# A change to a kernel

A Trainium2 kernel in raw Bass. Each change is traced through the code before it is run; then its result is given, and at the end why.

## The inputs

From the reference program:

~~~python
D_MODEL = 1024
BATCH = 1
SEQ = 1024
DEPTH = 1
PLE_DIM = 256
MIX_WIDTH = D_MODEL
POOL_WIDTH = MIX_WIDTH // 2
POOL_WINDOWS = (2, 4, 8, 16)
N_POOL_GROUPS = len(POOL_WINDOWS)
POOL_GROUP = POOL_WIDTH // N_POOL_GROUPS
HEAD_DIM = 64
ATTN_WIDTH = MIX_WIDTH - POOL_WIDTH
N_Q_HEADS = ATTN_WIDTH // HEAD_DIM
N_KV_HEADS = 2
GQA_GROUP = N_Q_HEADS // N_KV_HEADS
KV_WIDTH = N_KV_HEADS * HEAD_DIM
IN_WIDTH = POOL_WIDTH + ATTN_WIDTH + 2 * KV_WIDTH
WINDOW = 128
BLOCK = 128
D_FF = 4 * D_MODEL
LN_EPS = 1e-5
DEEPNORM_ALPHA = (2 * DEPTH) ** 0.25
DEEPNORM_BETA = (8 * DEPTH) ** -0.25
NEG_INF = -1e30
CHUNK = 64
N_PREV_CHUNKS = 8
BAND = (N_PREV_CHUNKS + 1) * CHUNK
H_A = 8
H_B = 8
W_A = H_A * HEAD_DIM
W_B = H_B * HEAD_DIM
W_MIX = W_A + W_B
W_IN = 3 * W_MIX
REL_CLIP = 128
SB_BLOCK = 128
D_FF_2 = 2816
CONV_WIDTH = 3
N_MOD = 6
EPS = 1e-6
_drawn_inputs = setup_inputs
def setup_inputs(seed=0):
    out = dict(first_inputs(seed))
    for name, value in second_inputs(seed + 1).items():
        if name != "x":
            out[name + "_2"] = value
    return out
def setup_inputs(seed=0):
    import zlib
    import numpy as np
    out = dict(_drawn_inputs(seed))
    spreads = {}
    factors = {'attn_sinks': 8.0, 'ln1_b': 2.676, 'b_ple_gate': 8.0, 'conv_b_2': 5.569}
    for name, (base, spread) in spreads.items():
        noise = np.random.default_rng([zlib.crc32(name.encode()), seed]).standard_normal(out[name].shape)
        drawn = base * np.exp(spread * noise) if base else spread * noise
        out[name] = __import__('jax').numpy.asarray(drawn.astype(out[name].dtype))
    for name, factor in factors.items():
        out[name] = (out[name] * factor).astype(out[name].dtype)
    return out
~~~

## The kernel

This version passes the check below. Parts that the changes do not touch are left out, as marked.

~~~python
import concourse.bass as bass
from concourse import mybir
from contextlib import ExitStack
F32 = mybir.dt.float32
F32R = mybir.dt.float32r
I32 = mybir.dt.int32
ALU = mybir.AluOpType
ACT = mybir.ActivationFunctionType
ds = bass.ds
P = 128
D = 1024
S = 1024
KT = D // P
RT = S // P
HB = 512
# ... lines 16 to 22 left out
WA = 5
# ... lines 24 to 42 left out
        rows, at = [], list(loads)
# ... lines 44 to 50 left out
        per = [at[0] - loads[0], at[1] - loads[1]]
# ... lines 52 to 58 left out
SEG = stream_table()
class Chain:
    def __init__(self, eng, sem):
        self.eng, self.sem, self.base, self.n, self.at = eng, sem, 0, 0, None
    def enter(self, i, per, first=0):
        self.base += self.n - first * per
        self.at, self.per, self.n = i, per, 0
    def leave(self, times):
        assert self.n == self.per, (self.n, self.per)
        self.base, self.at, self.n = self.base + times * self.per, None, 0
    def link(self, ins):
        ins.then_inc(self.sem, 1)
        self.n += 1
        if self.at is None:
            self.eng.wait_ge(self.sem, self.base + self.n)
        else:
            self.eng.wait_ge(self.sem, self.at * self.per + (self.base + self.n))
def build(nc, x, p, w_in, w_pool, pool_scale, attn_sinks, w_out, ln1_g, ln1_b, w_ff1, w_ff2,
# ... lines 77 to 83 left out
    with ctx:
        ctx.enter_context(nc.allow_non_contiguous_dma("per-feature vectors go to partitions"))
        def sem(name):
            return ctx.enter_context(nc.semaphore(name))
# ... lines 88 to 94 left out
        KB = 1024
        R_T = region(64 * KB)
        R_A = region(32 * KB)
        R_H = region(32 * KB)
        R_M = region(32 * KB)
        R_S = region(20 * KB)
        R_W = region(10 * KB)
        R_B = region(26 * KB + 64)
# ... lines 103 to 114 left out
        rows2 = place("rows2", [P, RT, D], F32, R_H)
# ... lines 116 to 125 left out
        att1.append(dict(att1[0], q=(place("q_hi1b", [P, S], F32R, R_H + 24 * KB),
                                     place("q_lo1b", [P, S], F32R, R_H + 28 * KB))))
        att2 = [qkv_set("2a", R_M, R_M + 8 * KB), qkv_set("2b", R_A, R_A + 8 * KB)]
# ... lines 129 to 160 left out
        sums = place("sums", [P, 2, S], F32, R_B + 8 * KB)
# ... lines 162 to 167 left out
        NA = WA * P
        prob2 = place("prob2", [P, 2, NA], F32, R_B)
# ... lines 170 to 216 left out
        rinv = small("rinv", [P, 16])
# ... lines 218 to 225 left out
        pd = ctx.enter_context(nc.psum_tensor("pd", [P, 2, 2 * HB], F32))
        pt = ctx.enter_context(nc.psum_tensor("pt", [P, 4, HB], F32))
# ... lines 228 to 232 left out
        split_hi = sem("split_hi")
        w_ready = sem("w_ready")
        tile_done = sem("tile_done")
        m_rows = sem("m_rows")
        t_free = sem("t_free")
        x_used = sem("x_used")
        m_free = sem("m_free")
        tp_done = sem("tp_done")
# ... lines 241 to 246 stand in the diff
        jb_lo = sem("jb_lo")
        loads = sem("loads")
        mid_out = sem("mid_out")
        mid_in = sem("mid_in")
        x_in = [sem("x_in0"), sem("x_in1")]
        x_back = [sem(f"x_back{r}") for r in range(RT)]
        base_consts = sem("base_consts")
        consts = sem("consts")
# ... lines 255 to 263 left out
        s_done = sem("s_done")
        nm_ready = sem("nm_ready")
# ... lines 266 to 269 left out
        pv_done = sem("pv_done")
# ... lines 271 to 283 left out
        o_done = sem("o_done")
# ... lines 285 to 344 left out
        TILE = {n: SEG[n]["tile"] for n in SEG}
# ... lines 346 to 353 left out
            n_ += k
        BSTEPS = [(hh, qt, c) for qt in range(8) for c in range(1 + (qt > 3)) for hh in range(2)]
        NB = len(BSTEPS)
        NS = 4 * NB
        def stick_step(z):
            hh, qt, c = BSTEPS[z % NB]
            nt = qt - 3 if c else min(qt + 1, 4)
            return z // NB, hh, qt, c, nt, 0 if c else qt + 1 - nt
# ... lines 362 to 367 stand in the diff
        JOBS2 = [("V", 0), ("V", 1), ("Q", 0), ("Q", 1), ("K", 0), ("K", 1), ("T", 0), ("T", 1)]
        NJ1, NJ2, NL2 = len(JOBS1), len(JOBS2), 6
        def job_plan(jobs, before, steps, total):
            work = [(e, kind, half, k) for e, (kind, half) in enumerate(jobs) if kind != "T" for k in range(KT)]
            parts = [[] for _ in range(total)]
            rest = work[before:]
            for g, w in enumerate(rest):
                parts[g * steps // len(rest)].append(w)
            for e, (kind, half) in enumerate(jobs):
# ... lines 377 to 385 stand in the diff
        def step1(g):
# ... lines 387 to 394 stand in the diff
            seg = SEG[name]
            u, slot, load, t = seg["rows"][c]
            def val(per, base):
                return base if i is None else i * per + base
            if u == "M":
                j = sum(r_[0] == "M" for r_ in seg["rows"][:c])
                hi, lo = mv_hi[:, j % 4, :], mv_lo[:, j % 4, :]
                free = (m_rows, val(8, 8 * CH[name])) if j == 0 else None
# ... lines 403 to 405 left out
            else:
                T = TILE[name] + t
                nk = 10 if name == "gate" else 8
                hi = st_hi[:, T % 2, 0:nk, :].rearrange("p k n -> p (k n)")
                lo = st_lo[:, T % 2, 0:nk, :].rearrange("p k n -> p (k n)")
                free = (tile_done, val(seg["tiles"], T - 1))
# ... lines 412 to 428 left out
        def _(sp):
# ... lines 430 to 487 left out
            def ff_units(name, i, i0):
                m, t = 0, 0 if name == "ffa" else 3
                for c, (u, slot, _, _) in enumerate(SEG[name]["rows"]):
                    room(name, None if isinstance(i, int) else i, c)
                    sp.sem_inc(loads, 1)
# ... lines 493 to 515 left out
            def in2_load(name, base, i, c):
                _, slot, _, _ = SEG[name]["rows"][c]
# ... lines 518 to 520 left out
            for i in range(SEG["in2a"]["n"]):
                for c in range(SEG["in2a"]["units"]):
                    if (i, c) == (0, 3):
                        sp.wait_ge(back_cp, KT)
# ... lines 525 to 536 left out
            def up_load(name, i, c, base, t, m):
                _, slot, _, _ = SEG[name]["rows"][c]
                room(name, i, c)
                sp.sem_inc(loads, 1)
# ... lines 541 to 566 left out
        def _(pool):
            def split(name, i, c):
# ... lines 569 to 575 left out
                if u == "M":
                    m = sum(r_[0] == "M" for r_ in seg["rows"][:c])
                    j, ch = m % 4, CH[name] + m // 4
                    if name == "out" and m == 0:
                        pool.wait_ge(s_done, 48)
                    if name == "out" and m >= 4:
                        if m == 4:
                            pool.wait_ge(pv_done, 64)
# ... lines 584 to 588 left out
                else:
                    T = TILE[name] + t
                    if name == "in2a" and (i, c) == (0, 2):
                        pool.wait_ge(tile_done, TILE["in2a"])
                        pool.wait_ge(ple_done, KT)
                    elif name in ("in2a", "in2b"):
                        w = T - TILE["in2a"] - 2
                        pool.wait_ge(jb_done, val(2 * NJ2, 4 * NJ1 + NJ2 * (w // 3) + 2 * (w % 3) + 2))
                    elif name == "in" and T >= 8:
                        pool.wait_ge(jb_done, NJ1 * (T - 7))
                    elif i is not None or T >= 2:
                        pool.wait_ge(tile_done, val(seg["tiles"], T - 1))
# ... lines 601 to 605 left out
                pool.tensor_tensor(hi.rearrange("p (k n) -> p k n", n=P), src.rearrange("p (k n) -> p k n", n=P),
                                   ones[:, :].unsqueeze(1).to_broadcast([P, nk, P]), ALU.mult).then_inc(split_hi, 1)
# ... lines 608 to 627 left out
            pool.sem_inc(base_consts, 1)
# ... lines 629 to 652 left out
        def _(pe):
            pe.wait_ge(base_consts, 1)
            def passes(out_ap, a_hi, a_lo, b_hi, b_lo, start, stop, check=False):
                pe.matmul(out_ap, a_hi, b_hi, start=start, stop=False, skip_group_check=check)
                pe.matmul(out_ap, a_hi, b_lo, start=False, stop=False, skip_group_check=check)
                return pe.matmul(out_ap, a_lo, b_hi, start=False, stop=stop, skip_group_check=check)
# ... lines 659 to 746 left out
            for half in range(2):
                for k in range(KT):
# ... lines 749 to 756 left out
                    last = passes(pd[:, 0, half * HB:(half + 1) * HB], st_hi[:, 0, k, :], st_lo[:, 0, k, :],
                                  actT_hi[:, k, half * HB:(half + 1) * HB],
                                  actT_lo[:, k, half * HB:(half + 1) * HB], k == 0, k == KT - 1, True)
            last.then_inc(tile_done, 1)
            def pool_mix(g):
# ... lines 762 to 765 left out
                for half in range(2):
                    last = passes(pt[:, half, :], pwr_hi[:, g, :], pwr_lo[:, g, :],
# ... lines 768 to 776 left out
            def product(bank, slot, half, k):
                return passes(pd[:, 0, bank * HB:(bank + 1) * HB], st_hi[:, slot, k, :], st_lo[:, slot, k, :],
                              actT_hi[:, k, half * HB:(half + 1) * HB], actT_lo[:, k, half * HB:(half + 1) * HB],
                              k == 0, k == KT - 1)
            def jobs1(j, part):
                for e, _, half, k in part:
                    if k == 0:
                        if half == 0:
                            pe.wait_ge(w_ready, 7 + j)
                        if j:
                            pe.wait_ge(jb_lo, NJ1 * j + e - 1)
                    last = product(half, j % 2, half, k)
                    if k == KT - 1:
                        last.then_inc(jb_done, 1)
            def jobs2(i, q, part):
                for e, kind, half, k in part:
# ... lines 793 to 810 stand in the diff
                if t:
                    tile(0, 0, t, 0, t)
                if t == 5:
                    pool_mix(3)
                elif 1 <= t <= 3:
                    pool_mix(t - 1)
            v_rows(5)
            pe.wait_ge(t_free, 6)
            for part in PLAN1[1]:
                jobs1(0, part)
            def nothing(s=0):
                pass
            def scores1(g):
                j, hh, qt, n = step1(g)
                (q_hi, q_lo), (k_hi, k_lo) = att1[j % 2]["q"], att1[j % 2]["k"]
                if g >= 2:
                    pe.wait_ge(nm_ready, g - 1)
                if hh == qt == 0:
                    pe.wait_ge(jb_lo, NJ1 * j + 2)
                b, k0 = slice(64 * hh, 64 * hh + 64), (qt + 1 - n) * P
                passes(pd[:, 1, g % 2 * HB:g % 2 * HB + n * P], q_hi[b, qt * P:(qt + 1) * P],
                       q_lo[b, qt * P:(qt + 1) * P], k_hi[b, k0:k0 + n * P],
                       k_lo[b, k0:k0 + n * P], True, True, True).then_inc(s_done, 1)
# ... lines 834 to 848 left out
            def outputs1(g):
                j, hh, qt, _ = step1(g)
# ... lines 851 to 855 left out
                if qt in (1, 4) and f:
                    pe.wait_ge(o_evac, 2 * f - (qt == 1))
# ... lines 858 to 879 left out
            pe.sem_inc(tile_done, 4)
            pe.sem_inc(o_done, 4)
            pe.sem_inc(o_head, 4)
            pe.sem_inc(pv_done, 64)
# ... lines 884 to 981 left out
            def back_tile(c):
                pe.wait_ge(xt_ready, c + 1 + (c == KT - 1))
# ... lines 984 to 1009 left out
            for c in range(KT - 1):
# ... lines 1011 to 1026 left out
            for half in range(2):
                if half:
                    pe.wait_ge(t_free, TILE["in2a"])
                for k in range(KT):
                    pe.wait_ge(mod_lo, 8 * half + k + 1)
                    alone("V", half, k)
                    alone("Q", half, k)
                    if (half, k) == (0, 1):
                        spread_rows(1)
            pe.wait_ge(w_ready, UN["in2a"] + 3)
            for half in range(2):
                pe.wait_ge(jb_hi, 4 * NJ1 + (3 if half else 1))
                for k in range(KT):
                    alone("K", half, k)
            for half in range(2):
                pe.wait_ge(jb_lo, 4 * NJ1 + 3 + half)
                for r in range(4):
# ... lines 1044 to 1062 stand in the diff
                    pe.wait_ge(pt_lo_s, N1 + z)
                for j in range(step2(z)[3]):
                    last = pe.transpose(ptT[:, j * P:(j + 1) * P], prob2[:, z % 2, j * P:(j + 1) * P], ident[:, :])
                last.then_inc(pt_done, 1)
            def outputs2(z):
                pair, hh, qt, n = step2(z)
# ... lines 1069 to 1079 stand in the diff
                              v[:, kt, :, hh, :], start=j == 0, stop=False, skip_group_check=True)
                    last = pe.matmul(o[:, 0:64], pT2_lo[:, z % 2, j * P:(j + 1) * P], v[:, kt, 0, hh, :],
# ... lines 1082 to 1096 stand in the diff
                if z0:
                    pe.wait_ge(b_stick, z0)
                if z0 % NB == 0:
                    pe.wait_ge(jb_lo, 4 * NJ1 + NL2 * (4 + pair) + 4)
                k0 = kt0 * P
                o = [pd[:, 1, hh * HB:hh * HB + nt * P] for hh in range(2)]
                for n, (q, k) in enumerate(((q_hi, k_hi), (q_hi, k_lo), (q_lo, k_hi))):
                    for hh in range(2):
                        b = slice(64 * hh, 64 * hh + 64)
                        last = pe.matmul(o[hh], q[b, qt * P:(qt + 1) * P], k[b, k0:k0 + nt * P], start=n == 0,
                                         stop=n == 2 and c == 1, skip_group_check=True)
                        if n == 2 and c == 1:
                            last.then_inc(b_s, 1)
                if c == 0:
                    for hh in range(2):
                        pe.matmul(o[hh][:, (nt - 1) * P:nt * P], ident_r[:, :], drop_r[:, :], start=False, stop=True,
                                  skip_group_check=True).then_inc(b_s, 1)
# ... lines 1114 to 1122 left out
            def outputs3(z):
                pair, hh, qt, c, nt, kt0 = stick_step(z)
                v = att2[pair % 2]["v"]
                if z % NB == 0:
                    pe.wait_ge(jb_lo, 4 * NJ1 + NL2 * (5 + pair))
                    if pair == 0:
                        pe.wait_ge(o_done, 8)
                if qt % 4 == c == 0 and half_of(z) >= 2:
# ... lines 1131 to 1163 left out
            def beside3(s):
                if s == 72:
                    pe.wait_ge(jb_lo, 4 * NJ1 + NL2 * 8)
# ... lines 1167 to 1199 left out
            pe.sem_inc(m_rows, 8)
            pe.sem_inc(tile_done, 24)
# ... lines 1202 to 1248 left out
        def _(act):
# ... lines 1250 to 1272 left out
            def to_actT(nk, k0=0):
                def f(b):
                    half, kt = b // nk, b % nk
                    return actT_hi[:, k0 + kt, half * HB:(half + 1) * HB]
                return f
            def tile_out(i, per, t, buf, func=ACT.Copy, **kw):
# ... lines 1279 to 1281 left out
                act.activation(buf[:, t % 2, :], pd[:, t % 2, :], func, **kw).then_inc(t_free, 1)
# ... lines 1283 to 1290 left out
                                   scale=pscale[:, t - 1:t]).then_inc(pool_out, 1)
            tile_out(0, 0, 5, evac_att)
            def stick_weight_hi(ends, q):
                for e, kind, half in ends:
                    u = next_unit(q, e) if kind != "T" and half else None
                    if u is not None:
                        hi, _, src, landed, _ = stick_unit(u)
                        act.wait_ge(*landed)
# ... lines 1299 to 1308 stand in the diff
                    elif kind == "T":
                        act.activation(kv["v"][:, 4 * half:4 * half + 4, 0, :, :],
                                       src.rearrange("p (r h c) -> p r h c", h=2, c=64), ACT.Copy).then_inc(jb_hi, 1)
                    elif kind == "Q":
                        act.activation(kv["q"][0][:, cols], src, ACT.Copy, scale=QSCALE).then_inc(jb_hi, 1)
                    else:
                        act.activation(kv["k"][0][:, cols], src, ACT.Copy).then_inc(jb_hi, 1)
            def value_hi(j):
                act.wait_ge(o_evac, 4 * j + 4)
                act.activation(actT_hi[:, 4 + j, :], o1T[:, j, :], ACT.Copy).then_inc(oc_hi, 1)
            def beside1(j, s):
                if j < 3:
                    job_hi(0, NJ1 * (j + 1), att1[(j + 1) % 2], ended(PLAN1[1][s]), None)
                elif s < 8 and s % 2 == 0:
                    if s == 0:
                        act.wait_ge(jb_done, 4 * NJ1)
                    act.activation(actT_hi[:, s // 2, :], ypool[:, s // 2, :], ACT.Copy).then_inc(yp_hi, 1)
                elif s in (8, 10, 12):
                    value_hi((s - 8) // 2)
            def exps1(g):
                n, s = step1(g)[3] * P, g % 16
                act.wait_ge(nm_ready, g + 1)
# ... lines 1331 to 1334 left out
            def parts1(g):
                qt, n = step1(g)[2:]
                f = g // 8
                act.wait_ge(pt_done, g + 1)
                if f:
                    act.wait_ge(ov_done, 7 * (f - 1) + min(qt + 1, 7))
                c0 = (2 * qt + 1 - n) * P
                act.activation(pT1_hi[:, c0:c0 + n * P], pt[:, 2 + g % 2, 0:n * P], ACT.Copy)\
# ... lines 1343 to 1361 left out
            act.sem_inc(t_free, 4)
# ... lines 1363 to 1365 left out
            act.dma_start(ext.ap()[:, 0:511].unsqueeze(2), bass.AP(rel_rev.tensor, 0, [[257, 8], [0, 511], [1, 1]])).then_inc(ext_in, 16)
# ... lines 1367 to 1381 left out
            def norm_rows(name, base, cols):
                for r in range(RT):
                    std_of(base + r)
                    act.wait_ge(shift_rdy, base + r + 1)
                    act.activation(acc[:, r, :], acc[:, r, :], ACT.Identity, bias=nmx[:, r:r + 1],
                                   scale=rinv[:, r:r + 1]).then_inc(row_done, 1)
# ... lines 1388 to 1390 left out
            def weight_hi(name, i, c):
                hi, _, src, free, landed, _ = unit_of(name, i, c)
# ... lines 1393 to 1471 left out
            def last_sig(half):
# ... lines 1473 to 1478 left out
                act.activation(gate_s[:, 1, c], pd[:, 1, c], ACT.Sigmoid, bias=b_gate[:, 7:8]).then_inc(sig_half, 1)
# ... lines 1480 to 1485 left out
            def last_root(half):
                act.wait_ge(sq_rows, half + 1)
                act.activation(rms[:, 4 * half:4 * half + 4], pd[:, 0, half * HB:half * HB + 4], ACT.Sqrt,
                               bias=eps[:, 1:2], scale=1.0 / D).then_inc(rms_rows, 1)
            def mod_cols_of(n):
                half, k = n // KT, n % KT
# ... lines 1492 to 1501 left out
            act.sem_inc(t_free, 1)
# ... lines 1503 to 1506 left out
            for pair in range(2):
                act.dma_start(bias2[pair][:, :, :], bass.AP(rel_rows, 2 * pair * (P * 768) + P - 1,
                                                            [[767, P], [P * 768, 2], [1, NA]])).then_inc(bias_in[pair % 2], 16)
            back_copy(6)
            for n in range(2 * KT):
                mod_cols_of(n)
                if n == 1:
                    back_copy(7)
            act.wait_ge(mid_out, 16 * RT)
            job_hi(0, 4 * NJ1, att2[0], [(e, kind, half) for e, (kind, half) in enumerate(ALONE)], "alone", 1)
            def bias_load(pair):
# ... lines 1518 to 1524 stand in the diff
            def parts2(z):
                n = step2(z)[3] * P
                act.wait_ge(pt_done, N1 + z + 1)
# ... lines 1528 to 1544 stand in the diff
                act.wait_ge(b_s, z + 1)
                if z >= 2:
                    act.wait_ge(b_w, z - 1)
                act.activation(keep[:, z % 2, 0:n], x, ACT.Sigmoid, scale=-1.0).then_inc(b_keep, 1)
                if z >= 3:
                    act.wait_ge(b_t, z - 2)
                act.activation(stick[:, z % 3, 0:n], x, ACT.Sigmoid).then_inc(b_stick, 1)
            def turned_hi(z):
# ... lines 1553 to 1557 left out
            def rows3_of(g):
                head, hf = g // 4 * 2 + g % 2, g // 2 % 2
                return (rows2[:, 4 * hf:4 * hf + 4, HB + 64 * head:HB + 64 * head + 64],
                        pt[:, g % 2, :].rearrange("p (r c) -> p r c", c=P))
            def mixed_hi(b, bank):
                job, half, kt = TPJ["o2"] + b, b // 4 % 2, b // 8 * 4 + b % 4
                act.wait_ge(tp_done, job + 1)
                act.activation(actT_hi[:, kt, half * HB:(half + 1) * HB], bank, ACT.Copy).then_inc(tp_hi, 1)
            def mix_weight_hi(c):
                hi, _, src, free, landed, _ = unit_of("out2", None, c)
# ... lines 1568 to 1571 left out
            def beside3(s):
                if 2 <= s < 10:
                    if s > 2:
                        act.wait_ge(oa_sq, s - 2)
                    act.activation(oa_junk[:, :], rows2[:, s - 2, 0:HB], ACT.Square,
                                   accum_out=ssq[:, s - 2:s - 1]).then_inc(oa_sq, 1)
                if s == 73:
                    act.wait_ge(bc_mm, 1)
                    act.wait_ge(oa_sq, 8)
                    act.activation(mix_gate[:, :], pd[:, 0, :], ACT.Copy).then_inc(gb_rows, 1)
# ... lines 1582 to 1590 left out
            act.wait_ge(o_done, 8)
# ... lines 1592 to 1606 left out
            act.sem_inc(t_free, 24)
# ... lines 1608 to 1686 left out
        def _(dve):
# ... lines 1688 to 1703 left out
            def T(t_, nk, k0=0):
                return lambda b: t_[:, k0 + b % nk, (b // nk) * HB:(b // nk + 1) * HB]
            tp_lo_plain("x", range(16), T(actT_hi, 8), T(actT_lo, 8))
# ... lines 1707 to 1709 left out
            dve.tensor_tensor(c_act[:, :], c_act[:, :], c_col[:, :], ALU.mult).then_inc(ada_used, 2)
            for g in range(4):
# ... lines 1712 to 1721 left out
                link(dve.tensor_tensor(src[:, 0:w], src[:, 0:w], wcount[:, 0:w], ALU.mult))
                link(dve.tensor_tensor(src[:, 0:w], src[:, 0:w], u[:, 0:w], ALU.subtract))
                link(dve.scalar_tensor_tensor(out=src[:, w:S], in0=src[:, w:S], scalar=1.0 / w, in1=u[:, w:S],
                                              op0=ALU.mult, op1=ALU.subtract))
                dve.sem_inc(x_used, 1)
# ... lines 1727 to 1730 left out
            split(att1[0]["k"][0][:, :], att1[0]["k"][1][:, :], evac_att[:, 0, :], x_used)
            dve.wait_ge(v_done, 1)
            split(att1[0]["v"][:, :, 0, :, :], att1[0]["v"][:, :, 1, :, :],
                  ptT.rearrange("p (r h c) -> p r h c", h=2, c=64), x_used)
            def stick_weight_lo(ends, q):
                for e, kind, half in ends:
                    u = next_unit(q, e) if kind != "T" and half else None
                    if u is not None:
# ... lines 1739 to 1750 stand in the diff
                        dve.scalar_tensor_tensor(out=lo[:, cols], in0=src, scalar=QSCALE, in1=hi[:, cols].bitcast(F32),
                                                 op0=ALU.mult, op1=ALU.subtract).then_inc(jb_lo, 1)
                    elif kind == "K":
                        hi, lo = kv["k"]
                        dve.tensor_tensor(lo[:, cols], src, hi[:, cols].bitcast(F32), ALU.subtract).then_inc(jb_lo, 1)
                    else:
                        v = kv["v"][:, 4 * half:4 * half + 4, :, :, :]
                        dve.tensor_tensor(v[:, :, 1, :, :], src.rearrange("p (r h c) -> p r h c", h=2, c=64),
                                          v[:, :, 0, :, :].bitcast(F32), ALU.subtract).then_inc(jb_lo, 1)
# ... lines 1760 to 1763 left out
            def beside1(j, s):
                if j < 3:
                    job_lo(0, NJ1 * (j + 1), att1[(j + 1) % 2], ended(PLAN1[1][s]), None)
                elif s < 8 and s % 2 == 0:
# ... lines 1768 to 1771 left out
                elif s in (8, 10, 12):
                    value_lo((s - 8) // 2)
            def top1(g):
                j, hh, qt, n = step1(g)
                s = g % 16
                dve.wait_ge(s_done, g + 1)
# ... lines 1778 to 1780 left out
                link(dve.tensor_tensor_reduce(out=logit1[:, g % 3, 0:n * P],
                                              in0=pd[:, 1, g % 2 * HB:g % 2 * HB + n * P],
# ... lines 1783 to 1785 left out
                dve.tensor_scalar(nmx[:, s:s + 1], mx[:, s:s + 1], sink[:, j + 4 * hh:j + 4 * hh + 1], -1.0,
                                  ALU.max, ALU.mult).then_inc(nm_ready, 1)
            def scale1(g):
# ... lines 1789 to 1791 left out
                dve.tensor_scalar(prob1[:, g % RING, 0:n], prob1[:, g % RING, 0:n], rinv[:, s:s + 1], None,
                                  ALU.mult).then_inc(scaled, 1)
            def low1(g):
                qt, n = step1(g)[2:]
                dve.wait_ge(pt_hi_s, g + 1)
                c0 = (2 * qt + 1 - n) * P
                dve.tensor_tensor(pT1_lo[:, c0:c0 + n * P], pt[:, 2 + g % 2, 0:n * P],
                                  pT1_hi[:, c0:c0 + n * P].bitcast(F32), ALU.subtract).then_inc(pt_lo_s, 1)
# ... lines 1800 to 1812 left out
            dve.sem_inc(x_used, 4)
# ... lines 1814 to 1819 left out
            def shift(r, n):
                dve.wait_ge(std_done, n)
                link(dve.reciprocal(rinv[:, r:r + 1], std[:, r % 2:r % 2 + 1]))
                dve.scalar_tensor_tensor(out=nmx[:, r:r + 1], in0=mv2[:, r % 2, 0:1], scalar=-1.0,
                                         in1=rinv[:, r:r + 1], op0=ALU.mult, op1=ALU.mult).then_inc(shift_rdy, 1)
# ... lines 1825 to 1868 left out
            def weight_lo(name, i, c):
                hi, lo, src, _, _, n = unit_of(name, i, c)
                dve.wait_ge(split_hi, n)
                dve.tensor_tensor(lo, src, hi.bitcast(F32), ALU.subtract).then_inc(w_ready, 1)
            def ada_step(i, k):
# ... lines 1874 to 1882 left out
                if k == 7:
                    dve.wait_ge(ada_used, i * 8 + 10)
                    dve.sem_inc(ada_full, 1)
# ... lines 1886 to 1971 left out
            def row_diag(half):
                c = slice(4 * half, 4 * half + 4)
                dve.wait_ge(rms_rows, half + 1)
                link(dve.reciprocal(rinv[:, c], rms[:, c]))
                dve.tensor_tensor(rdiag[:, c, :], ident[:, :].unsqueeze(1).to_broadcast([P, 4, P]),
                                  rinv[:, c].unsqueeze(2).to_broadcast([P, 4, P]), ALU.mult).then_inc(rdiag_rdy, 1)
            def scale_cols(n):
                half, k = n // KT, n % KT
                dve.wait_ge(r_cast, half + 1)
                dve.tensor_tensor(scaled_T[:, n % 4, :], xT[:, k, half * HB:(half + 1) * HB], pt[:, half, :],
                                  ALU.mult).then_inc(xs_rdy, 1)
            def mod_rest(n):
                half, k = n // KT, n % KT
                c = slice(half * HB, (half + 1) * HB)
# ... lines 1986 to 1996 left out
            for n in range(1, 2 * KT + 1):
                if n < 2 * KT:
                    scale_cols(n)
                mod_rest(n - 1)
            dve.sem_inc(x_used, 8)
            job_lo(0, 4 * NJ1, att2[0], [(e, kind, half) for e, (kind, half) in enumerate(ALONE)], "alone", 1)
            def mask_bias(pair):
                dve.wait_ge(bias_in[pair % 2], 16 * (pair // 2 + 1))
                dve.memset(bias2[pair % 2][0:64, :, 576:640], -BIG)
# ... lines 2006 to 2017 stand in the diff
                dve.tensor_scalar(nmx[:, s:s + 1], mx[:, s:s + 1], -1.0, None, ALU.mult).then_inc(nm_ready, 1)
            def low2(z):
                n = step2(z)[3] * P
                dve.wait_ge(pt_hi_s, N1 + z + 1)
# ... lines 2022 to 2053 stand in the diff
                head, hf = g // 4 * 2 + g % 2, g // 2 % 2
                return (rows2[:, 4 * hf:4 * hf + 4, HB + 64 * head:HB + 64 * head + 64],
                        pt[:, g % 2, :].rearrange("p (r c) -> p r c", c=P))
            def tails(z):
                pair, hh, qt, c, nt, kt0 = stick_step(z)
                f, n, c1 = hh, nt * P, S - (qt + 1 - kt0 - nt) * P
                kept = keep[:, z % 2, 0:n][:, ::-1]
                dve.wait_ge(b_keep, z + 1)
                link(dve.tensor_tensor_scan(tail[:, f % 2, c1 - n:c1][:, ::-1], kept, kept,
                                            tail[:, f % 2, c1:c1 + 1], ALU.mult, ALU.min))
                w = stick[:, z % 3, 0:n]
                dve.wait_ge(b_stick, z + 1)
                dve.tensor_tensor(w, w, tail[:, f % 2, c1 - n + 1:c1 + 1], ALU.mult).then_inc(b_w, 1)
# ... lines 2067 to 2071 left out
            def inverse_roots(out_, sums_, width):
                n = out_.shape[1]
                v, t = rsq_v[:, 0:n], rsq_t[:, 0:n]
                link(dve.tensor_scalar(v, sums_, 1.0 / width, RMS_EPS, ALU.mult, ALU.add))
                link(dve.tensor_scalar(out_.bitcast(I32), v.bitcast(I32), -0.5, 1597463007.0, ALU.mult, ALU.add))
                for _ in range(3):
                    link(dve.tensor_tensor(t, out_, out_, ALU.mult))
                    link(dve.tensor_tensor(t, t, v, ALU.mult))
                    link(dve.tensor_scalar(t, t, -0.5, 1.5, ALU.mult, ALU.add))
                    link(dve.tensor_tensor(out_, out_, t, ALU.mult))
            def mixed_lo(b, bank):
                job, half, kt = TPJ["o2"] + b, b // 4 % 2, b // 8 * 4 + b % 4
                c = slice(half * HB, (half + 1) * HB)
                dve.wait_ge(tp_hi, job + 1)
                dve.tensor_tensor(actT_lo[:, kt, c], bank, actT_hi[:, kt, c].bitcast(F32), ALU.subtract)\
                    .then_inc(tp_lo, 1)
            def mix_weight_lo(c):
                hi, lo, src, _, _, n = unit_of("out2", None, c)
                dve.wait_ge(split_hi, n)
                dve.scalar_tensor_tensor(out=lo, in0=src, scalar=gab[:, c:c + 1], in1=hi.bitcast(F32),
                                         op0=ALU.mult, op1=ALU.subtract).then_inc(w_ready, 1)
            def first_half_sum(n):
# ... lines 2094 to 2098 left out
                dve.scalar_tensor_tensor(out=half_gated[:, h, :], in0=pd[:, 0, c], scalar=rsq_a[:, r:r + 1],
                                         in1=mix_gate[:, c], op0=ALU.mult, op1=ALU.mult).then_inc(c0_free, 1)
# ... lines 2101 to 2141 left out
            dve.sem_inc(x_used, 24)
            dve.sem_inc(m_free, 8)
# ... lines 2144 to 2148 left out
            def second_sum(r):
# ... lines 2150 to 2154 left out
                dve.scalar_tensor_tensor(out=gated1[:, :], in0=pdr(r), scalar=rsq_b[:, r:r + 1], in1=mix_gate[:, :],
                                         op0=ALU.mult, op1=ALU.mult).then_inc(m_free, 1)
# ... lines 2157 to 2191 left out
            def up_tiles(i, name, nh, first, f0, last=False):
                at = 0 if i is None else i
                per = 0 if i is None else 8
                for j in range(nh):
                    dve.wait_ge(x_used, at * per + (first + 2 * j))
                    for v in range(2):
# ... lines 2198 to 2207 left out
                        if v == 0:
                            ins.then_inc(cv_done, 1)
                            dve.wait_ge(cv_done, at * 4 + (f0 + j + 1))
                            dve.sem_inc(x_used, 1)
# ... lines 2212 to 2237 left out
            def final_row(r):
# ... lines 2239 to 2242 left out
                dve.scalar_tensor_tensor(out=evac[:, r % 2, :], in0=acc[:, r, :], scalar=rinv[:, r:r + 1],
                                         in1=row_g[:, :], op0=ALU.mult, op1=ALU.mult).then_inc(fin_rdy, 1)
            for r in range(RT):
                gated_row(r, row_b, gated2, 8 * CH["upb"] + r, lambda: dve.wait_ge(m_rows, 8 * CH["upb"] + r + 1))
                dve.wait_ge(m_free, 8 * CH["upb"] + r + 1)
                dve.sem_inc(row_done, 1)
# ... lines 2249 to 2256 left out
def kernel(**inputs):
# ... lines 2258 to 2263 left out
    for name in _INS:
# ... lines 2265 to 2269 left out
        args.append(nc.dram_tensor(f"in_{name}", a.shape, _mybir.dt.from_np(a.dtype), kind="ExternalInput").ap())
    args.append(nc.dram_tensor("out_0", (1, S, D), F32, kind="ExternalOutput").ap())
# ... lines 2272 to 2274 left out
~~~

## The check

Each version is built for the chip and then run in the instruction-level simulator with its race detector on. The run must end, and the outputs must be finite and agree with the reference within bounds. A version can fail by a data race, a semaphore race, a deadlock, NaN or inf, wrong values, a read of memory that it has not written, or a refusal by the build. The simulator fills memory that was never written with NaN and refuses most reads of bytes that still belong to an earlier tile. The race detector takes semaphore waits and drains, with what follows from them, as order. Queue order serves between TensorE's matmuls and transposes, except in the row-tile case below; on another engine it does not order a compute instruction's write after an earlier compute instruction's read, whatever the distance. It also counts as data races, when nothing orders them, two engines on one PSUM bank and 32-partition quadrant, reads included; two matmuls from different row tiles of one tiling mode into one bank and quadrant; and two Pool instructions in which different Q7 cores both read or both write the same 16 partitions, the cores being counted from each operand's start partition. A wait on an engine's compute instruction covers its earlier compute instructions. Most reads of SBUF or PSUM bytes last written under another tensor's name are refused, padding included.

## Change 1, to the kernel above

~~~diff
--- before.py
+++ after.py
@@ -241,6 +241,7 @@
         tp_hi = sem("tp_hi")
         tp_lo = sem("tp_lo")
         o_head = sem("o_head")
+        o_half = sem("o_half")
         o_rows = sem("o_rows")
         jb_done = sem("jb_done")
         jb_hi = sem("jb_hi")
@@ -362,6 +363,8 @@
         def half_of(z):
             pair, hh, qt = stick_step(z)[:3]
             return pair * 4 + qt // 4 * 2 + hh
+        def half2_ended(z):
+            return z // 16 * 4 + z % 16 // 8 * 2 + z % 2 if 0 <= z < N2 and z % 8 >= 6 else None
         def half_ended(z):
             return half_of(z) if 0 <= z < NS and stick_step(z)[2:4] in ((3, 0), (7, 1)) else None
         JOBS1 = [("Q", 0), ("Q", 1)]
@@ -377,9 +380,18 @@
                 if kind == "T":
                     parts[total - 2 + half].append((e, kind, half, KT - 1))
             return work[:before], parts
+        def pair_plan():
+            parts = [[] for _ in range(16)]
+            for e, (kind, half) in enumerate(JOBS2):
+                if kind == "T":
+                    parts[14 + half].append((e, kind, half, KT - 1))
+                else:
+                    for k in range(KT):
+                        parts[1 + 2 * e + k // 4].append((e, kind, half, k))
+            return parts
         PLAN1 = job_plan(JOBS1, 0, 11, 16)
         N1 = 64
-        PLAN_A = job_plan(JOBS2, 0, 14, 16)
+        PLAN_A = pair_plan()
         N2 = 64
         PLAN_B = job_plan(JOBS2, 0, 21, NB)
         ALONE = [("V", 0), ("Q", 0), ("V", 1), ("Q", 1), ("K", 0), ("K", 1), ("T", 0), ("T", 1)]
@@ -387,8 +399,14 @@
             j, s = g // 16, g % 16
             return j, s // 8, s % 8, min(s % 8, 1) + 1
         def step2(z):
-            qt = z % 8
-            return z // 16, z // 8 % 2, qt, min(qt, WA - 1) + 1
+            qt = z % 16 // 2
+            return z // 16, z % 2, qt, min(qt, WA - 1) + 1
+        def col2(z):
+            return 8 * (z % 2) + z % 16 // 2
+        def logits2(hh, n):
+            if n > 4:
+                return pd[:, :, :].rearrange("p a b -> p (a b)")[:, HB + hh * 896:HB + hh * 896 + n * P]
+            return pd[:, 1, hh * HB:hh * HB + n * P]
         def ended(part):
             return [(e, kind, half) for e, kind, half, k in part if k == KT - 1]
         def unit_of(name, i, c):
@@ -793,18 +811,26 @@
                     if k == 0 or kind == "T":
                         if kind != "T" and half == 0:
                             pe.wait_ge(w_ready, i * 6 + (UN["in2a"] + 3 * q + e // 2 + 1))
-                        if e in (2, 3):
+                        if q < 5:
+                            if e in (1, 2):
+                                pe.wait_ge(jb_hi, i * (2 * NJ2) + (4 * NJ1 + NJ2 * q + e))
+                            else:
+                                pe.wait_ge(jb_lo, i * (2 * NL2) + (4 * NJ1 + NL2 * q + max(e - 2, 0)))
+                        elif (q, e) == (5, 0):
+                            pe.wait_ge(jb_lo, i * (2 * NL2) + (4 * NJ1 + NL2 * q))
+                        elif e in (2, 3):
                             pe.wait_ge(jb_hi, i * (2 * NJ2) + (4 * NJ1 + NJ2 * q + e - 1))
                         elif e < 2:
                             pe.wait_ge(jb_lo, i * (2 * NL2) + (4 * NJ1 + NL2 * q + e - 1))
                         else:
                             pe.wait_ge(jb_lo, i * (2 * NL2) + (4 * NJ1 + NL2 * q + e - 3))
+                    bank = half if q >= 5 else 0
                     if kind == "T":
                         for r in range(4):
-                            last = pe.transpose(pd[:, 0, half * HB + r * P:half * HB + (r + 1) * P],
+                            last = pe.transpose(pd[:, 0, bank * HB + r * P:bank * HB + (r + 1) * P],
                                                 v_cols[:, (4 * half + r) * P:(4 * half + r + 1) * P], ident[:, :])
                     else:
-                        last = product(half, (3 * q + e // 2 + 1) % 2, half, k)
+                        last = product(bank, (3 * q + e // 2 + 1) % 2, half, k)
                     if k == KT - 1:
                         last.then_inc(jb_done, 1)
             for t in range(6):
@@ -1044,19 +1070,40 @@
                     last = pe.transpose(pd[:, 0, half * HB + r * P:half * HB + (r + 1) * P],
                                         v_cols[:, (4 * half + r) * P:(4 * half + r + 1) * P], ident[:, :])
                 last.then_inc(jb_done, 1)
-            def scores2(z):
-                pair, hh, qt, n = step2(z)
+            def scores2(z0):
+                pair, _, qt, n = step2(z0)
                 (q_hi, q_lo), (k_hi, k_lo) = att2[pair % 2]["q"], att2[pair % 2]["k"]
-                if z:
-                    pe.wait_ge(nm_ready, N1 + z)
-                if z % 16 == 0:
+                if z0:
+                    pe.wait_ge(nm_ready, N1 + z0)
+                if z0 % 16 == 0:
                     pe.wait_ge(jb_lo, 4 * NJ1 + NL2 * pair + 4)
-                b, k0 = slice(64 * hh, 64 * hh + 64), (qt - n + 1) * P
-                for c0 in range(0, n * P, HB):
-                    c1 = min(c0 + HB, n * P)
-                    last = passes(pd[:, 1, c0:c1], q_hi[b, qt * P:(qt + 1) * P], q_lo[b, qt * P:(qt + 1) * P],
-                                  k_hi[b, k0 + c0:k0 + c1], k_lo[b, k0 + c0:k0 + c1], True, True)
-                last.then_inc(s_done, 1)
+                terms = ((q_hi, k_hi), (q_hi, k_lo), (q_lo, k_hi))
+                def term(hh, m, c0, c1):
+                    b, k0 = slice(64 * hh, 64 * hh + 64), (qt - n + 1) * P
+                    q, k = terms[m]
+                    return pe.matmul(logits2(hh, n)[:, c0:c1], q[b, qt * P:(qt + 1) * P], k[b, k0 + c0:k0 + c1],
+                                     start=m == 0, stop=m == 2, skip_group_check=True)
+                if n <= 4:
+                    for m in range(3):
+                        for hh in range(2):
+                            last = term(hh, m, 0, n * P)
+                            if m == 2:
+                                last.then_inc(s_done, 1)
+                else:
+                    a_small, a_main = (HB, HB + P), (0, HB)
+                    b_small, b_main = (0, P), (P, P + HB)
+                    term(0, 0, *a_small)
+                    term(1, 0, *b_main)
+                    term(0, 1, *a_small)
+                    term(0, 2, *a_small)
+                    term(1, 1, *b_main)
+                    term(0, 0, *a_main)
+                    term(1, 2, *b_main)
+                    term(0, 1, *a_main)
+                    term(1, 0, *b_small)
+                    term(0, 2, *a_main).then_inc(s_done, 1)
+                    term(1, 1, *b_small)
+                    term(1, 2, *b_small).then_inc(s_done, 1)
             def turn2(z):
                 pe.wait_ge(p_ready, N1 + z + 1)
                 if z:
@@ -1069,11 +1116,13 @@
                 v = att2[pair % 2]["v"]
                 if z % 16 == 0:
                     pe.wait_ge(jb_lo, 4 * NJ1 + NL2 * pair + 6)
-                    pe.wait_ge(o_done, 4 + pair)
-                if z % 16 == 8:
-                    pe.wait_ge(o_head, 4 + pair + 1)
+                    if pair == 0:
+                        pe.wait_ge(o_done, 4)
+                g = pair * 4 + qt // 4 * 2 + hh
+                if qt % 4 == 0 and g >= 2:
+                    pe.wait_ge(o_half, g - 1)
                 pe.wait_ge(pt_lo_s, N1 + z + 1)
-                o = pt[:, qt // 4, (qt % 4) * P:(qt % 4 + 1) * P]
+                o = pt[:, hh, (qt % 4) * P:(qt % 4 + 1) * P]
                 for j in range(n):
                     kt = qt - n + 1 + j
                     pe.matmul(o.rearrange("p (a b) -> p a b", b=64), pT2_hi[:, z % 2, j * P:(j + 1) * P],
@@ -1082,15 +1131,15 @@
                                      start=False, stop=j == n - 1, skip_group_check=True)
                 last.then_inc(pv_done, 1)
             scores2(0)
-            for z in range(N2 + 1):
+            for z in range(N2 + 2):
+                if z % 2 and z + 1 < N2:
+                    scores2(z + 1)
+                if 1 <= z < N2 + 1:
+                    turn2(z - 1)
                 if z < N2:
-                    jobs2(0, 1 + z // 16, PLAN_A[1][z % 16])
-                if z + 1 < N2:
-                    scores2(z + 1)
-                if z < N2:
-                    turn2(z)
-                if z:
-                    outputs2(z - 1)
+                    jobs2(0, 1 + z // 16, PLAN_A[z % 16])
+                if z >= 2:
+                    outputs2(z - 2)
             def scores3(z0):
                 pair, _, qt, c, nt, kt0 = stick_step(z0)
                 (q_hi, q_lo), (k_hi, k_lo) = att2[pair % 2]["q"], att2[pair % 2]["k"]
@@ -1299,10 +1348,11 @@
                         if u == 17:
                             act.wait_ge(w_ready, UN["in2a"] + 17)
                         act.activation(hi, src, ACT.Copy).then_inc(split_hi, 1)
-            def job_hi(i, n, kv, ends, q, q_slot=0):
+            def job_hi(i, n, kv, ends, q, q_slot=0, one=False):
                 for e, kind, half in ends:
                     act.wait_ge(jb_done, i * (2 * NJ2) + (n + e + 1))
-                    src = pd[:, q_slot if kind == "Q" else 0, half * HB:(half + 1) * HB]
+                    bank = 0 if one else half
+                    src = pd[:, q_slot if kind == "Q" else 0, bank * HB:(bank + 1) * HB]
                     cols = slice(half * HB, (half + 1) * HB)
                     if kind == "V":
                         act.activation(v_cols[:, cols], src, ACT.Copy).then_inc(jb_hi, 1)
@@ -1518,7 +1568,7 @@
                 act.dma_start(bias2[pair % 2][:, :, :], bass.AP(rel_rows, 2 * pair * (P * 768) + P - 1,
                                                                 [[767, P], [P * 768, 2], [1, NA]])).then_inc(bias_in[pair % 2], 16)
             def exps2(z):
-                s, n = z % 16, step2(z)[3] * P
+                s, n = col2(z), step2(z)[3] * P
                 act.wait_ge(nm_ready, N1 + z + 1)
                 act.activation(prob2[:, z % 2, 0:n], prob2[:, z % 2, 0:n], ACT.Exp, bias=nmx[:, s:s + 1],
                                accum_out=den[:, s:s + 1]).then_inc(p_ready, 1)
@@ -1528,17 +1578,17 @@
                 if z >= 2:
                     act.wait_ge(pv_done, N1 + z - 1)
                 act.activation(pT2_hi[:, z % 2, 0:n], ptT[:, 0:n], ACT.Copy).then_inc(pt_hi_s, 1)
-            for z in range(N2 + 1):
-                if z:
-                    parts2(z - 1)
+            for z in range(N2 + 2):
+                if 2 <= z < N2 + 2:
+                    parts2(z - 2)
+                if 1 <= z <= N2:
+                    q, part = 1 + (z - 1) // 16, ended(PLAN_A[(z - 1) % 16])
+                    job_hi(0, 4 * NJ1 + NJ2 * q, att2[q % 2], part, q, one=True)
+                    stick_weight_hi(part, q)
                 if z < N2:
                     exps2(z)
                     if z % 16 == 1 and 16 < z < 48:
                         bias_load(z // 16 + 1)
-                if z:
-                    q, part = 1 + (z - 1) // 16, ended(PLAN_A[1][(z - 1) % 16])
-                    job_hi(0, 4 * NJ1 + NJ2 * q, att2[q % 2], part, q)
-                    stick_weight_hi(part, q)
             def signs(z):
                 n = stick_step(z)[4] * P
                 x = pd[:, 1, z % 2 * HB:z % 2 * HB + n]
@@ -1739,12 +1789,13 @@
                         hi, lo, src, _, n = stick_unit(u)
                         dve.wait_ge(split_hi, n)
                         dve.tensor_tensor(lo, src, hi.bitcast(F32), ALU.subtract).then_inc(w_ready, 1)
-            def job_lo(i, n, kv, ends, q, q_slot=0):
+            def job_lo(i, n, kv, ends, q, q_slot=0, one=False):
                 for e, kind, half in ends:
                     if kind == "V":
                         continue
                     dve.wait_ge(jb_hi, i * (2 * NJ2) + (n + e + 1))
-                    src = pd[:, q_slot if kind == "Q" else 0, half * HB:(half + 1) * HB]
+                    bank = 0 if one else half
+                    src = pd[:, q_slot if kind == "Q" else 0, bank * HB:(bank + 1) * HB]
                     cols = slice(half * HB, (half + 1) * HB)
                     if kind == "Q":
                         hi, lo = kv["q"]
@@ -2006,12 +2057,13 @@
                 link(dve.memset(bias2[pair % 2][64:128, :, 0:64], -BIG))
             def top2(z):
                 pair, hh, _, n = step2(z)
-                s, n = z % 16, n * P
-                dve.wait_ge(s_done, N1 + z + 1)
+                x = logits2(hh, n)
+                s, n = col2(z), n * P
+                dve.wait_ge(s_done, N1 + (z // 2 + 1) * 2)
                 if z >= 2:
                     dve.wait_ge(pt_done, N1 + z - 1)
                 dve.memset(nmx[:, s:s + 1], 0.0)
-                link(dve.tensor_tensor_reduce(out=prob2[:, z % 2, 0:n], in0=pd[:, 1, 0:n],
+                link(dve.tensor_tensor_reduce(out=prob2[:, z % 2, 0:n], in0=x,
                                               in1=bias2[pair % 2][:, hh, NA - n:NA], scale=1.0,
                                               scalar=-3e38, op0=ALU.add, op1=ALU.max,
                                               accum_out=mx[:, s:s + 1]))
@@ -2022,32 +2074,35 @@
                 dve.tensor_tensor(pT2_lo[:, z % 2, 0:n], ptT[:, 0:n], pT2_hi[:, z % 2, 0:n].bitcast(F32),
                                   ALU.subtract).then_inc(pt_lo_s, 1)
             def head_out(g):
-                dve.wait_ge(pv_done, N1 + 8 * g + 8)
-                c = slice(8 * (g % 2), 8 * (g % 2) + 8)
-                o_out = rows2[:, :, 64 * g:64 * g + 64]
+                pair, half, hh = g // 4, g // 2 % 2, g % 2
+                dve.wait_ge(pv_done, N1 + 16 * pair + 8 * half + 6 + hh + 1)
+                c = slice(8 * hh + 4 * half, 8 * hh + 4 * half + 4)
+                head = 2 * pair + hh
+                o_out = rows2[:, 4 * half:4 * half + 4, 64 * head:64 * head + 64]
                 link(dve.reciprocal(rinv[:, c], den[:, c]))
-                o = pt[:, 0:2, :].rearrange("p a (b n) -> p (a b) n", n=P)
+                o = pt[:, hh, :].rearrange("p (b n) -> p b n", n=P)
                 link(dve.tensor_copy(o_out, o[:, :, 0:64]))
                 link(dve.tensor_tensor(o_out, o_out, o[:, :, 64:P], ALU.add))
-                if g < 7:
-                    dve.sem_inc(o_done if g % 2 else o_head, 1)
-                last = dve.tensor_tensor(o_out, o_out, rinv[:, c].unsqueeze(2).to_broadcast([P, 8, 64]), ALU.mult)
-                if g == 7:
+                dve.sem_inc(o_half, 1)
+                last = dve.tensor_tensor(o_out, o_out, rinv[:, c].unsqueeze(2).to_broadcast([P, 4, 64]), ALU.mult)
+                if g % 4 == 3:
                     last.then_inc(o_done, 1)
                 else:
                     link(last)
             mask_bias(0)
             mask_bias(1)
-            for z in range(N2 + 2):
+            for z in range(N2 + 4):
                 if z < N2:
                     top2(z)
+                if 2 <= z < N2 + 2:
+                    low2(z - 2)
                 if 1 <= z <= N2:
-                    low2(z - 1)
-                    q, part = 1 + (z - 1) // 16, ended(PLAN_A[1][(z - 1) % 16])
-                    job_lo(0, 4 * NJ1 + NJ2 * q, att2[q % 2], part, q)
+                    q, part = 1 + (z - 1) // 16, ended(PLAN_A[(z - 1) % 16])
+                    job_lo(0, 4 * NJ1 + NJ2 * q, att2[q % 2], part, q, one=True)
                     stick_weight_lo(part, q)
-                if z >= 9 and (z - 9) % 8 == 0:
-                    head_out((z - 9) // 8)
+                g = half2_ended(z - 3)
+                if g is not None:
+                    head_out(g)
                 if z in (28, 44):
                     mask_bias(z // 16 + 1)
             def rows3_of(g):
~~~

### Trace

1. Hunks in order.
- New semaphore `o_half`.
- `half2_ended`: the steps that end a half of a head.
- `pair_plan`: projection jobs in parts 1 to 12, transposes in 14 and 15.
- `step2` alternates `hh` each step; `col2` picks columns of `nmx`, `mx`, `den`; `logits2` picks regions of `pd`.
- `jobs2`: for q < 5 every job goes to bank 0, with new `jb_hi` and `jb_lo` waits.
- `scores2` computes both heads per call; two `s_done` increments.
- `outputs2` writes `pt[:, hh]`, waits on `o_half`, drops the `o_head` wait.
- PE loop reordered.
- `job_hi`, `job_lo`: flag `one` reads bank 0.
- ACT loop delays `parts2` by two; `exps2` uses `col2`.
- `top2`: new source and `s_done` count.
- `head_out` per half; DVE loop reordered.

2. Bank map. `pd` is [P, 2, 1024] fp32, so flat columns 0-511 are its bank 0, 512-1023 bank 1, 1024-1535 bank 2, 1536-2047 bank 3. For n ≤ 4, `pd[:, 1, hh * HB:...]` puts hh 0 in bank 2 and hh 1 in bank 3. For n = 5, hh 0 spans 512-1151 and hh 1 spans 1408-2047. So `a_main` is bank 1, `a_small` is 1024-1151 (bank 2), `b_small` is 1408-1535 (bank 2), `b_main` is bank 3. Each matmul stays inside one bank and at most 512 columns.

3. Row tiles in `scores2`. `b = slice(64 * hh, 64 * hh + 64)` starts the operands at partition 0 for hh 0 and 64 for hh 1. The Trainium skill, "TensorE: Matmul & The Clock Gate", takes the row tile from the operands' start partition, so these are two row tiles of one mode. The stationary operand has 128 columns, so every output covers all four quadrants. Calls z0 = 0, 2, 4, 6 have qt 0 to 3, n 1 to 4: separate banks, no meeting. Between calls, `pe.wait_ge(nm_ready, N1 + z0)` follows both `top2` reads, each behind `s_done` at `N1 + (z // 2 + 1) * 2`, which orders one call's writes before the next call's.

4. Call z0 = 8: qt 4, n 5. Do the two row tiles share a bank with nothing between? `term(0, 0..2, *a_small)` writes bank 2 from row tile 0 as matmuls 1, 3, 4. `term(1, 0, *b_small)` writes bank 2 from row tile 64 as matmul 9. Between them lie only `a_main` and `b_main` matmuls of the same tiling mode; there is no wait and no drain. The first `s_done` increment sits on matmul 10, after `b_small` has begun, and PE never waits on it inside the call. The Trainium skill, "PSUM — Partial Sum Buffer", states that different row tiles may not access one bank at the same time and that software has to synchronise them, disjoint columns or not. The check withholds queue order across row tiles. The pair is unordered on every schedule, and recurs at qt 4 to 7 of all four pairs.

5. Written bits in bank 2. `b_small` with `start=True` clears the bits of the whole bank, but all three `a_small` terms are issued earlier and nothing accumulates there afterwards. The order of the twelve terms protects the sums; it does nothing for step 4.

6. Bank 0 jobs, q = 1, bases `jb_hi` 8 + 8 = 16 and `jb_lo` 8 + 6 = 14. e = 0 waits `jb_lo` 14, the last T read of the `ALONE` jobs. e = 1 waits `jb_hi` 17 (V0 copied), e = 2 waits 18 (V1). e = 3 to 7 wait `jb_lo` 15 to 19: Q0, Q1, K0, K1, T0, each DVE read coming after the ACT read. Every overwrite follows its last reader. For (5, 0) the wait is `jb_lo` 38, T1 of q = 4, the last bank 0 read.

7. Bank 1 handover. `ALONE` T1 is read from bank 1 up to `jb_lo` 14; `a_main` first writes it at PE trip 7, after `outputs2(0)` waited `jb_lo` 14 at trip 2. Before the stick jobs reuse bank 1, `turn2(63)` waits `p_ready`, which follows the last `nm_ready`.

8. Can the loops stall? PE trip 1: `scores2(2)` needs `nm_ready` N1+2 from `top2(0)`, `top2(1)`, which need only `s_done` N1+2. Trip 2: `turn2(1)` needs `low2(0)` (DVE trip 2, after `top2(2)`, needing `s_done` N1+4 and `pt_done` N1+1, both issued at trip 1) and `parts2(0)` (ACT trip 2). Trip 3: `scores2(4)` needs `top2(3)`, needing `pt_done` N1+2 from trip 2; job e = 1 needs `job_hi` at ACT trip 3, behind `parts2(1)`, also met. Trip 15: `scores2(16)` needs `jb_lo` 18 from DVE trip 13; T1 needs `jb_lo` 19 from DVE trip 15, behind `top2(15)` and `low2(13)`, whose inputs PE issued by trip 14. Last: `parts2(63)` at ACT trip 65 needs `turn2(63)` of PE trip 64. No cycle appears. `next_unit` and `stick_unit`, which time the weight splits, are left out.

9. Outputs. `half2_ended` gives g = 0, 1, 2, 3 at z = 6, 7, 14, 15; `head_out(0)` waits `pv_done` N1+7, the count of `outputs2(6)`. `outputs2(8)` has g = 2, bank `pt[:, 0]`, and waits `o_half` 1, raised after the linked copy and add of `head_out(0)` at DVE trip 9; PE reaches it at trip 10. `outputs2(9)` waits 2 for `pt[:, 1]`. DVE reads one bank while PE writes the other. `o_done` ends at 4 + 4 = 8, matching `pe.wait_ge(o_done, 8)`. `o_head` now stops at 4; any later wait on it is in lines left out.

10. Statistics. `col2` for z = 0, 2, 4, 6 gives 0 to 3, the slice `c` of g = 0; z = 9 to 15 odd gives 12 to 15, the slice of g = 3. `head_out(3)` reads `den` at DVE trip 18 with a link; `exps2(25)` rewrites column 12 only after `nm_ready` from the later `top2(25)`. `prob2[:, z % 2]` stays guarded by `pt_done` N1+z-1, and `pT2_hi` by `pv_done` N1+z-1. `bias_load(2)` follows `exps2(17)`, hence `top2(15)`.

11. Weighing. Counts, handovers and accumulation flags hold in the printed lines, operands are legal, and trips 0 to 6 run clean. The first fault should come at PE trip 7, `scores2(8)`: `a_small` from row tile 0 and `b_small` from row tile 64 write bank 2 on the same quadrants with queue order alone. It is certain on every schedule, so the race detector is expected to report a PSUM bank conflict there.

Verdict before the run: it fails with a data race (chance of passing: 17 in 100).

### Result

The version failed with a data race.

~~~text
PsumBankConflict: PSUM bank conflict (core 0): PE WRITE(pd) and the earlier PE WRITE(pd) both use PSUM bank 2, partitions 0-31, and nothing orders them: the earlier instruction is PE instruction #5594 and engine PE is only synchronized with PE instructions through #5572. PSUM collision: two Tensor Engine matmuls from different row tiles (stationary operands at SBUF partitions 0 and 64, tiling mode 64x128) write the same PSUM bank quadrant (partitions 0-127 and 0-127) without ordering. The PE array runs different row tiles of one tiling mode concurrently; on trn2 this is NRT error 1004 (PSUM_COLLISION) at 4 or more fp32 columns per matmul and silently wrong sums at 1-2 columns.
Prior Instruction I-4865 :  PE Matmult out=[dt.float32@pd_set+1024:[[2048, 128], [1, 128]]] in=[dt.float32r@k_hi2a_70_set+512:[[1024, 64], [1, 128]], dt.float32r@q_lo2a_69_set+512:[[1024, 64], [1, 128]]] start_tensor_calc=False stop_tensor_calc=True tile_size=(64, 128) tile_position=(0, 0) 
Current Instruction I-4870 :  PE Matmult out=[dt.float32@pd_set+1408:[[2048, 128], [1, 128]]] in=[dt.float32r@k_hi2a_70_set+65536:[[1024, 64], [1, 128]], dt.float32r@q_hi2a_68_set+66048:[[1024, 64], [1, 128]]] start_tensor_calc=True stop_tensor_calc=False tile_size=(64, 128) tile_position=(64, 0) 
~~~

## Trying a fix

Step 4 found this fault: I-4865 is the last `a_small` matmul (pd+1024), I-4870 the first `b_small` (pd+1408), stationary partitions 0 and 64, bank 2. A repair can make PE wait for `a_small`; `s_done` on `term(0, 2, *a_main)` covers it, if `b_small` starts afterwards.

~~~diff
--- before.py
+++ after.py
@@ -1101,6 +1101,7 @@
                     term(1, 2, *b_main)
                     term(0, 1, *a_main)
+                    term(0, 2, *a_main).then_inc(s_done, 1)
+                    pe.wait_ge(s_done, N1 + z0 + 1)
                     term(1, 0, *b_small)
-                    term(0, 2, *a_main).then_inc(s_done, 1)
                     term(1, 1, *b_small)
                     term(1, 2, *b_small).then_inc(s_done, 1)
~~~

Before call z0 the count is N1 + z0, so N1 + z0 + 1 is reached exactly by the last `a_main`, which covers all three `a_small` matmuls. The call's second increment comes after this wait, so it cannot satisfy it early, and totals stay unchanged. PE waits only on a matmul already issued, so no deadlock arises. The remaining risk is a later fault hidden by this one, chiefly in left-out weight handovers or earlier writes to `rows2`. Chance of passing: 80 in 100.

The patched version passed the check.

The run confirms that a PE wait on `s_done` between the last `a_small` and `b_small` satisfies the check in all n = 5 calls, and that nothing later fails; the patched version was not run on a chip. The patch cures the fault but orders more than it needs: `b_small` also waits for `a_main`, which writes another bank. By the printed lines, the first `s_done` increment on the last `a_small` would do, since `top2` waits for both increments of a call; that was not run.

## Why change 1 failed

The rule is that of the Trainium skill, "PSUM — Partial Sum Buffer": matmuls from different row tiles of one tiling mode may not use one bank and quadrant unless software orders them, disjoint columns or not. The old `scores2` ran one head per call behind `pe.wait_ge(nm_ready, N1 + z)`, which ordered the previous call's writes. The hazard is real on trn2; whether these two overlap with four other matmuls between them was not run on a chip.

The trace in hindsight. The verdict before the run was right, by the real cause. Step 4 decided it, on the bank map of step 2. Step 8 left open `next_unit` and `stick_unit`, and step 9 any left-out wait on `o_head`. The patched version keeps all of these unchanged and passes, so in the simulator they neither stall nor race; the bank 0 and bank 1 handovers of steps 6 and 7 hold there too.

To carry over. When a change packs the outputs of matmuls from different row tiles of one tiling mode (here operands that start at partitions 0 and 64) into PSUM, map every output slice to its bank and quadrants, and where two row tiles land in one bank and quadrant, look for a semaphore wait or a drain between the last write of one and the first write of the other. Spacing them apart in TensorE's queue is not order.
